# Two-layer decoder with gated recurrence, sink attention and product-key expert layers

A Trainium2 kernel in raw Bass, and a series of changes to it. Each change is traced through the code, then its result is given.

Weights arrive as a numbered stream of units: SP loads each into one of four `raw` slots, ACT writes its rounded part to `hi`, DVE or Pool writes the remainder to `lo`, and the tensor engine uses both. `raw_in`, `hi_ready`, `lo_ready` and `unit_done` count units, so every step must take each unit once and in order. The stages are `hgrn`, `peer(0)`, `attention` and `peer(1)`, each ending in a layer norm that updates `h_row`. In `peer`, each token block's choices are transposed on the tensor engine and copied out by ACT. DVE, Pool, ACT and the tensor engine then build the gates from one-hot products in 16 trips of 16 tokens, with `wk` and `acc` in PSUM.

## The inputs

The reference program's inputs, by name, type and shape:

~~~text
x: float32 [1, 256, 1024]
positions: int32 [1, 256]
hg_w_in: float32 [1, 1024, 4096]
hg_lb: float32 [2, 1024]
hg_norm_w: float32 [1, 1024]
hg_w_o: float32 [1, 1024, 1024]
sw_w_q: float32 [1, 1024, 1024]
sw_sinks: float32 [1, 16]
sw_w_o: float32 [1, 1024, 1024]
w_kv: float32 [1024, 512]
peer_w_q: float32 [2, 1024, 2048]
peer_sub_keys: float32 [2, 8, 2, 128, 128]
peer_u: float32 [2, 16384, 1024]
peer_v: float32 [2, 16384, 1024]
ln_mix_g: float32 [2, 1024]
ln_mix_b: float32 [2, 1024]
ln_ffn_g: float32 [2, 1024]
ln_ffn_b: float32 [2, 1024]
~~~

## The kernel

This version passes the check below. Parts that the changes do not touch are left out, as marked.

~~~python
from contextlib import ExitStack
import numpy as np
import concourse.bass as bass
from concourse import mybir
F32 = mybir.dt.float32
F32R = mybir.dt.float32r
BF16 = mybir.dt.bfloat16
I32 = mybir.dt.int32
U32 = mybir.dt.uint32
ALU = mybir.AluOpType
ACT = mybir.ActivationFunctionType
AX = mybir.AxisListType.X
P = 128
D = 1024
SEQ = 256
TB = SEQ // P
DC = D // P
HEADS = 8
CHUNK = 32
NCH = SEQ // CHUNK
CPB = P // CHUNK
QH = 16
KVH = 4
GRP = QH // KVH
HD = D // QH
ROPE = HD // 4
HALF = ROPE // 2
THETA = 500000.0
TOPK = 16
NKEYS = 128
NHC = 2 * HEADS
DEPTH = 2
ALPHA = (2.0 * DEPTH) ** 0.25
LN_EPS = 1e-5
RMS_EPS = 1e-6
LOWEST = -3.0e38
TWO_PI = 6.283185307179586
# ... lines 38 to 40 left out
PI_IN = 3.1415925
ROUND = 12582912.0
UNIT = 1024
RAW = 4
RING = 4
AHEAD = 2
U_F = 0
U_Q = U_F + DC
U_I = U_Q + DC
U_G = U_I + DC
# ... lines 51 to 53 left out
U_KV = U_EARLY0 + 2 * NKEYS
U_WQ = U_KV + DC // 2
U_O1 = U_WQ + DC
U_PQ1 = U_O1 + DC
U_EARLY1 = U_PQ1 + NHC
N_UNITS = U_EARLY1 + 2 * NKEYS
EARLY = 24
EARLY_EXP = 4
TILES_LOOP = 4
TRIPS = (NKEYS - EARLY - 4) // TILES_LOOP
U_PQ = (U_PQ0, U_PQ1)
U_EARLY = (U_EARLY0, U_EARLY1)
U_DOWN = tuple(u + EARLY for u in U_EARLY)
U_REST = tuple(u + 2 * EARLY for u in U_EARLY)
U_END = tuple(u + 2 * NKEYS for u in U_EARLY)
OH = 8
QT = 512 // NKEYS
GATE_TRIPS = SEQ // (4 * QT)
STOP_UNITS = {1: U_PQ0 + 4, 2: U_KV + 4, 3: U_PQ1 + 4}
def head_at(j):
    return 2 * (j % 2) + j // 2
class Chain:
    def __init__(self, eng, sem):
        self.eng, self.sem, self.n, self.more = eng, sem, 0, 0
    def __call__(self, ins):
        self.n += 1
        ins.then_inc(self.sem, 1)
        self.eng.wait_ge(self.sem, self.n + self.more)
    def enter(self, i, per_trip):
        self.start, self.per_trip, self.more = self.n, per_trip, i * per_trip
    def leave(self, trips):
        assert self.n - self.start == self.per_trip, (self.n - self.start, self.per_trip)
        self.n, self.more = self.start + self.per_trip * trips, 0
def build(nc, xT, positions, stream, keys, lb, norm_w, sinks, ln, out, stages=99):
    with ExitStack() as ctx:
        def sb(name, shape, dt=F32):
            return ctx.enter_context(nc.sbuf_tensor(name, shape, dt))
        def sem(name):
            return ctx.enter_context(nc.semaphore(name))
# ... lines 93 to 110 left out
        def overlaid(*groups):
            sizes = []
            keep = {}
            for g in groups:
                inner = ExitStack()
                for name, shape, dt in g:
                    keep[name] = inner.enter_context(nc.sbuf_tensor(name, shape, dt))
                sizes.append(sum(int(np.prod(s[1:])) * (2 if dt == BF16 else 4) for _, s, dt in g))
                inner.close()
            ctx.enter_context(nc.sbuf_tensor(f"room_{groups[0][0][0]}", [P, max(sizes) // 4], F32))
# ... lines 121 to 166 left out
        B = type("Big", (), big)
        h_row, ln_par = B.h_row, B.ln_par
        acc = ctx.enter_context(nc.psum_tensor("acc", [P, TB, D], F32))
        wk = ctx.enter_context(nc.psum_tensor("wk", [P, 4, 512], F32))
# ... lines 171 to 195 left out
        weighted_pool, weighted_act = sem("weighted_pool"), sem("weighted_act")
        gate_mm, gate_read, early_weighed = sem("gate_mm"), sem("gate_read"), sem("early_weighed")
        w_hi_ready = sem("w_hi_ready")
        act_ready, w_ready, tile_done = sem("act_ready"), sem("w_ready"), sem("tile_done")
        aq_read, akv_read, roped, a_turned, a_turn_read = (
            sem("aq_read"), sem("akv_read"), sem("roped"), sem("a_turned"), sem("a_turn_read"))
        logits, shifted, probs, p_turned, p_read, a_out, a_norm = (
# ... lines 203 to 205 left out
        block = ctx.enter_context(nc.Block())
        def split_hi(act, c, i=0):
            if type(i) is int and c + RING * i >= N_UNITS:
                return
            act.wait_ge(raw_in[c % RAW], 16 * (c // RAW + 1) + 16 * i)
            if type(i) is not int or c >= RING:
                act.wait_ge(unit_done, c - RING + 1 + RING * i)
            act.activation(hi[:, c % RING, :], raw[:, c % RAW, :], ACT.Copy).then_inc(hi_ready, 1)
        def split_lo(eng, c, i=0):
            if type(i) is int and c + RING * i >= N_UNITS:
                return
            eng.wait_ge(hi_ready, c + 1 + RING * i)
            eng.tensor_tensor(lo[:, c % RING, :], raw[:, c % RAW, :], hi[:, c % RING, :].bitcast(F32),
                              ALU.subtract).then_inc(lo_ready, 1)
        @block.sync
        def _(sp):
            n_units = N_UNITS if stages > 90 else STOP_UNITS.get(stages, N_UNITS)
            for c in range(RING):
                sp.dma_start(raw[:, c % RAW, :], stream[c]).then_inc(raw_in[c % RAW], 16)
                if c == 0:
                    xt_raw = B.o_row[:].rearrange("p a b -> p (a b)").rearrange("p (c t) -> p c t", c=DC)
                    for k in range(4):
                        sp.dma_start(xt_raw[:, 2 * k:2 * k + 2, :], xT[:, 2 * k:2 * k + 2, :]).then_inc(
                            xT_in[k], 16)
            with sp.Fori(1, n_units // RING) as i:
                for c in range(RING):
                    sp.wait_ge(lo_ready, c - RAW + 1 + RING * i)
                    sp.dma_start(raw[:, c % RAW, :], stream[bass.ds(c + RING * i, 1)].rearrange(
                        "o p f -> (o p) f")).then_inc(raw_in[c % RAW], 16)
            sp.wait_ge(row_ready, {1: 4, 2: 6, 3: 8}.get(stages, 10))
            sp.dma_start(out, h_row[:]).then_inc(stored, 16)
            sp.wait_ge(stored, 16)
        @block.gpsimd
        def _(pool):
            own = Chain(pool, pool_own)
# ... lines 241 to 261 left out
            pool.memset(B.att[:], 0.0).then_inc(consts, 1)
            pool.wait_ge(lo_ready, U_Q + AHEAD)
            with pool.Fori(0, (U_O0 - U_Q) // RING) as i:
                for c in range(RING):
                    split_lo(pool, U_Q + AHEAD + c, i)
            def weigh_onehots(l):
                def step(c, i):
                    n = 4 * GATE_TRIPS * l + c
                    pool.wait_ge(onehot1_ready, 2 * GATE_TRIPS * l + c // 2 + 1 + 2 * i)
                    if n >= 4 or type(i) is not int:
                        pool.wait_ge(gate_mm, n - 3 + 4 * i)
                    gate = gateT[:, bass.ds(4 * QT * i + QT * c, QT)]
                    pool.tensor_tensor(
                        weighted[:, c],
                        onehot1[:, c // 2, :, c % 2 * QT:(c % 2 + 1) * QT].rearrange("p k t -> p t k"),
                        gate.unsqueeze(2).broadcast_to([P, QT, NKEYS]), ALU.mult).then_inc(
                        weighted_pool, 1)
                pool.wait_ge(choice_read, TB * (l + 1))
                for c in range(3):
                    step(c, 0)
                with pool.Fori(1, GATE_TRIPS) as i:
                    for c in range(3):
                        step(c, i)
            for k in range(min(2 * DEPTH, stages)):
                if k % 2 == 0:
                    pool.wait_ge(unit_done, (U_O0, U_O1)[k // 2] + 1)
                    pool.dma_start(B.keys_t[:], keys[k // 2]).then_inc(keys_in, 16)
                else:
                    pool.wait_ge(unit_done, U_END[k // 2] - 8)
                for a in range(2):
                    pool.dma_start(ln_par[:, a, :], ln[k, a:a + 1, :].rearrange("a d -> (a d)")
                                   .partition_broadcast(P)).then_inc(par_in, 16)
                if k % 2 == 0 and stages > k + 1:
                    pool.wait_ge(lo_ready, U_PQ[k // 2] + AHEAD)
                    with pool.Fori(0, (NHC + EARLY) // RING) as i:
                        for c in range(RING):
# ... lines 298 to 308 left out
        def _(pe):
            def col_unit(c, i, bank, parts=None):
                pe.wait_ge(lo_ready, c + 1 + RING * i)
                s = c % RING
                for dc in range(DC):
                    if parts is not None and dc % 2 == 0:
                        pe.wait_ge(parts, dc // 2 + 1)
                    wh, wl = hi[:, s, dc * P:(dc + 1) * P], lo[:, s, dc * P:(dc + 1) * P]
                    o = wk[:, bank, 0:SEQ]
                    pe.matmul(o, wh, hT_hi[:, dc, :], start=(dc == 0), stop=False)
                    pe.matmul(o, wh, hT_lo[:, dc, :], start=False, stop=False)
                    last = pe.matmul(o, wl, hT_hi[:, dc, :], start=False, stop=(dc == DC - 1))
                last.then_inc(unit_done, 1)
            def residual(tb):
                t = slice(tb * P, (tb + 1) * P)
# ... lines 324 to 329 left out
            def row_unit(u, k, dsts, start=True, block0=None):
                pe.wait_ge(lo_ready, u + k + 1)
                s = (u + k) % RING
                for tb in range(TB):
# ... lines 334 to 342 left out
                    if tb == 0 and block0 is not None:
                        last.then_inc(block0, 1)
                last.then_inc(unit_done, 1)
            def row_units(u, dsts, start=True, block0=None):
                for k in range(4):
                    row_unit(u, k, dsts, start, block0 if k == 3 else None)
# ... lines 349 to 437 left out
            def choice_step(l, c, i):
                n = NHC * l + c
                if n >= 2 or type(i) is not int:
                    pe.wait_ge(q_ready, n - 1 + 4 * i)
                col_unit(U_PQ[l] + c, i, c % 2)
                if c >= 1:
                    scores(l, c - 1, i)
            def peer(l):
# ... lines 446 to 461 left out
                pe.wait_ge(sc_copied, NHC * (l + 1))
                for c in range(4):
                    col_unit(U_EARLY[l] + c, 0, c)
                with pe.Fori(1, EARLY // 4) as i:
                    for c in range(4):
                        pe.wait_ge(act_ready, NKEYS * l + c - 3 + 4 * i)
                        col_unit(U_EARLY[l] + c, i, c)
                pe.wait_ge(act_ready, NKEYS * l + EARLY)
                for tb in range(TB):
                    pe.wait_ge(choice_ready, TB * l + tb + 1)
                    for a, src in enumerate((B.gate[:, tb].rearrange("p h k -> p (h k)"),
                                             B.key_sel[:, tb, 0, :], B.key_sel[:, tb, 1, :])):
                        last = pe.transpose(wk[:, tb, a * P:(a + 1) * P], src, ident[:])
                    last.then_inc(choice_turned, 1)
                def gate_step(c, i):
                    n = 4 * GATE_TRIPS * l + c
                    pe.wait_ge(onehot2_ready, 2 * GATE_TRIPS * l + c // 2 + 1 + 2 * i)
                    if c < 3:
                        pe.wait_ge(weighted_pool, 3 * GATE_TRIPS * l + c + 1 + 3 * i)
                    else:
                        pe.wait_ge(weighted_act, GATE_TRIPS * l + 1 + i)
                    if n >= 4 or type(i) is not int:
                        pe.wait_ge(gate_read, n - 3 + 4 * i)
                        pe.wait_ge(early_weighed, 2 * GATE_TRIPS * l + c // 2 - 1 + 2 * i)
                    for b in range(QT):
                        last = pe.matmul(wk[:, c, b * P:(b + 1) * P], onehot2[:, c // 2, c % 2 * QT + b, :],
                                         weighted[:, c, b, :], start=True, stop=True)
                    last.then_inc(gate_mm, 1)
                pe.wait_ge(choice_read, TB * (l + 1))
                for c in range(4):
                    gate_step(c, 0)
                with pe.Fori(1, GATE_TRIPS) as i:
                    for c in range(4):
                        gate_step(c, i)
                def down(c, i, n, slot, final=False):
                    pe.wait_ge(lo_ready, c + 1 + RING * i)
                    pe.wait_ge(w_ready, NKEYS * l + n + 1)
                    s = c % RING
                    for tb in range(TB):
                        wh, wl = w_hi[:, slot, tb * P:(tb + 1) * P], w_lo[:, slot, tb * P:(tb + 1) * P]
                        for half in range(2):
                            f = slice(half * 512, (half + 1) * 512)
                            pe.matmul(acc[:, tb, f], wh, hi[:, s, f], start=False, stop=False,
                                      skip_group_check=True)
                            pe.matmul(acc[:, tb, f], wh, lo[:, s, f], start=False, stop=False,
                                      skip_group_check=True)
                            last = pe.matmul(acc[:, tb, f], wl, hi[:, s, f], start=False, stop=final,
                                             skip_group_check=True)
                        if tb == 0 and final:
                            last.then_inc(sum_block0, 1)
                    last.then_inc(unit_done, 1)
                with pe.Fori(0, EARLY // 4) as i:
                    for c in range(4):
                        down(U_DOWN[l] + c, i, c + 4 * i, c % 2)
                u = U_REST[l]
                pe.wait_ge(gate_read, 4 * GATE_TRIPS * (l + 1))
                pe.wait_ge(early_weighed, 2 * GATE_TRIPS * (l + 1))
                col_unit(u, 0, EARLY % 4)
                col_unit(u + 1, 0, (EARLY + 1) % 4)
                down(u + 2, 0, EARLY, 0)
                with pe.Fori(0, TRIPS) as i:
                    for b in range(TILES_LOOP):
                        n = EARLY + 1 + b
                        c = u + 3 + 2 * b
                        pe.wait_ge(act_ready, NKEYS * l + n - 2 + 4 * i)
                        col_unit(c, 2 * i, (n + 1) % 4)
                        down(c + 1, 2 * i, n + 4 * i, n % 2)
                c = U_END[l] - 5
                for n in (NKEYS - 3, NKEYS - 2):
                    pe.wait_ge(act_ready, NKEYS * l + n - 2)
                    col_unit(c, 0, (n + 1) % 4)
                    down(c + 1, 0, n, n % 2)
                    c += 2
                down(c, 0, NKEYS - 1, (NKEYS - 1) % 2, True)
            def attention():
                row_units(U_KV, [wk[:, tb, :] for tb in range(TB)])
                row_units(U_WQ, [acc[:, 0, tb * 512:(tb + 1) * 512] for tb in range(TB)])
                def turn_group(g, blocks):
                    bank = (g + 2) % 4
                    for b in range(4):
                        last = pe.transpose(wk[:, bank, b * P:(b + 1) * P], blocks[b], ident[:])
                    last.then_inc(a_turned, 1)
                pe.wait_ge(roped, 1)
                for tb in range(TB):
                    turn_group(tb, [B.k2_row[:, tb, b].rearrange("p r d -> p (r d)") for b in range(KVH)])
                row_units(U_WQ + 4, [acc[:, 1, tb * 512:(tb + 1) * 512] for tb in range(TB)])
                pe.wait_ge(akv_read, 1)
                for half in range(2):
                    for tb in range(TB):
                        g = TB * (1 + half) + tb
                        pe.wait_ge(roped, g)
                        if g >= 4:
                            pe.wait_ge(a_turn_read, g - 3)
                        turn_group(g, [B.q_row[:, tb, (4 * half + b) * P:(4 * half + b + 1) * P]
                                       for b in range(4)])
                def logit_step(n):
                    tb, kv = divmod(n, KVH)
                    if n == 0:
                        pe.wait_ge(a_turn_read, 4)
                        pe.wait_ge(aq_read, 2)
                    if n == 2:
                        pe.wait_ge(a_turn_read, 6)
                    if n >= 2:
                        pe.wait_ge(shifted, n - 1)
                    for j in range(GRP):
                        h = GRP * kv + head_at(j)
                        r = slice(h % 2 * HD, (h % 2 + 1) * HD)
                        lhs = B.aqT[r, h // 2, tb * P:(tb + 1) * P]
                        keys = slice(0, 2 * P) if tb else slice(0, P)
                        o = acc[:, n % 2, j * 256 + (0 if tb else P):(j + 1) * 256]
                        last = pe.matmul(o, lhs, B.k2T[r, kv, keys], start=True, stop=True)
                    last.then_inc(logits, 1)
# ... lines 574 to 598 left out
                for n in range(TB * KVH + 2):
# ... lines 600 to 606 left out
                    if n >= 2:
                        out_step(n - 2)
                pe.wait_ge(a_norm, TB * KVH)
                turn(3, B.ao_row)
                for g in range(2):
# ... lines 612 to 623 left out
        def _(act):
            own = Chain(act, act_own)
            def turn_step(n):
                for g in range(4):
                    tb, half = divmod(g, 2)
                    act.wait_ge(turned, 4 * n + g + 1)
                    act.activation(hT_hi[:, 4 * half:4 * half + 4, tb * P:(tb + 1) * P],
                                   wk[:, g, :].rearrange("p (b t) -> p b t", b=4),
                                   ACT.Copy).then_inc(turn_hi, 1)
            def norm_step(k):
                act.wait_ge(var_ready, k + 1)
                act.activation(rstd[:], rinv[:], ACT.Sqrt).then_inc(rstd_ready, 1)
            def hgrn():
                xt_raw = B.o_row[:].rearrange("p a b -> p (a b)").rearrange("p (c t) -> p c t", c=DC)
                split_hi(act, 0)
                for k in range(4):
                    act.wait_ge(xT_in[k], 16)
                    act.activation(hT_hi[:, 2 * k:2 * k + 2, :], xt_raw[:, 2 * k:2 * k + 2, :],
                                   ACT.Copy).then_inc(xT_hi_ready, 1)
                split_hi(act, 1)
                for c in range(DC):
                    split_hi(act, U_F + c + AHEAD)
                    act.wait_ge(unit_done, U_F + c + 1)
                    act.activation(B.fT[:, c, :], wk[:, c % 4, 0:SEQ], ACT.Sigmoid).then_inc(proj_read, 1)
                act.wait_ge(lb_shift, 1)
                act.activation(B.lb_t[:], B.lb_t[:], ACT.Exp).then_inc(lb_exp, 1)
                with act.Fori(0, 2) as i:
                    for c in range(4):
                        split_hi(act, U_Q + c + AHEAD, i)
                        act.wait_ge(unit_done, U_Q + c + 1 + RING * i)
                        act.activation(B.qT[:, bass.ds(4 * i + c, 1), :].rearrange("p o t -> p (o t)"),
                                       wk[:, c, 0:SEQ], ACT.Silu).then_inc(proj_read, 1)
                for g in range(2):
                    for k in range(4):
                        split_hi(act, U_I + 4 * g + k + AHEAD)
                    act.wait_ge(unit_done, U_I + 4 * g + 4)
                    act.activation(B.v_row[:, :, g * 512:(g + 1) * 512], wk[:, 2 * g:2 * g + 2, :],
                                   ACT.Copy).then_inc(row_read, 1)
                for g in range(4):
                    tb, half = divmod(g, 2)
                    act.wait_ge(kl_turned, g + 1)
                    act.activation(B.kl_row[:, tb, half * 512:(half + 1) * 512], wk[:, g, :],
                                   ACT.Copy).then_inc(kl_read, 1)
                for k in range(4):
                    split_hi(act, U_G + k + AHEAD)
                act.wait_ge(consts, 1)
                for a, scale in enumerate((0.0, 1.0, 0.0)):
                    last = act.activation(ident_pad[:, a, :], ident[:], ACT.Copy, scale=scale)
                last.then_inc(ident_ready, 1)
                act.wait_ge(angles, 1)
                act.activation(sin_t[:], B.red[:], ACT.Sin).then_inc(tables, 1)
                act.wait_ge(angles, 2)
                act.activation(cos_t[:], B.ang[:], ACT.Sin).then_inc(tables, 1)
                act.wait_ge(unit_done, U_G + 4)
                act.activation(B.g_row[:, :, 0:512], acc[:, :, 0:512], ACT.Silu).then_inc(row_read, 1)
                for k in range(2):
                    split_hi(act, U_G + 4 + k + AHEAD)
                for tb in range(TB):
                    act.wait_ge(o_sum, tb + 1)
                    act.activation(B.o_row[:, tb, :], acc[:, tb, :], ACT.Copy).then_inc(o_copied, 1)
                for k in range(2, 4):
                    split_hi(act, U_G + 4 + k + AHEAD)
                for tb in range(TB):
                    act.wait_ge(o_sq, tb + 1)
                    act.activation(B.ssq[:, tb, :], B.ssq[:, tb, :], ACT.Sqrt).then_inc(o_rms, 1)
                act.wait_ge(unit_done, U_G + 8)
                act.activation(B.g_row[:, :, 512:1024], wk[:, 0:2, :], ACT.Silu).then_inc(row_read, 1)
                turn_step(0)
                for u in range(U_O0, U_O0 + DC):
                    split_hi(act, u + AHEAD)
                norm_step(0)
                turn_step(1)
            def peer(l):
                def q_step(c, i):
                    n = NHC * l + c
                    act.wait_ge(unit_done, U_PQ[l] + c + 1 + RING * i)
                    if n >= 2 or type(i) is not int:
                        act.wait_ge(sc_ready, n - 1 + 4 * i)
                    act.activation(B.q_t[:, c % 2, :], wk[:, c % 2, 0:SEQ], ACT.Copy).then_inc(
                        q_ready, 1)
                def s_step(c, i):
                    n = NHC * l + c
                    act.wait_ge(sc_ready, n + 1 + 4 * i)
                    if n >= 2 or type(i) is not int:
                        act.wait_ge(sc_done, n - 1 + 4 * i)
                    act.activation(B.sc[:, c % 2].rearrange("p b k -> p (b k)"),
                                   wk[:, 2 + c % 2, 0:SEQ], ACT.Copy).then_inc(sc_copied, 1)
                for c in range(4):
                    split_hi(act, U_PQ[l] + c + AHEAD)
# ... lines 713 to 715 left out
                with act.Fori(1, 4) as i:
                    for c in range(4):
                        split_hi(act, U_PQ[l] + c + AHEAD, i)
                        if c == 0:
                            act.wait_ge(unit_done, U_PQ[l] + 1 + RING * i)
                            act.wait_ge(sc_ready, NHC * l - 1 + 4 * i)
                            act.activation(B.q_t[:, 0, :], wk[:, 0, 0:SEQ], ACT.Copy).then_inc(
                                q_ready, 1)
                            s_step(3, i - 1)
                        else:
                            q_step(c, i)
                            s_step(c - 1, i)
                s_step(3, 3)
                for tb, (first, last) in enumerate(((0, EARLY_EXP), (EARLY_EXP, EARLY // 4))):
                    with act.Fori(first, last) as i:
                        for c in range(4):
                            split_hi(act, U_EARLY[l] + c + AHEAD, i)
                            act.wait_ge(unit_done, U_EARLY[l] + c + 1 + RING * i)
                            act.activation(B.gates[:, bass.ds(4 * i + c, 1), :].rearrange(
                                "p o t -> p (o t)"), wk[:, c, 0:SEQ], ACT.Gelu).then_inc(act_ready, 1)
                    act.wait_ge(gate_in, TB * l + tb + 1)
                    act.activation(B.gate[:, tb], B.gate[:, tb], ACT.Exp).then_inc(gate_exp, 1)
                for tb in range(TB):
                    act.wait_ge(choice_turned, TB * l + tb + 1)
                    t = slice(tb * P, (tb + 1) * P)
                    act.activation(gateT[:, t], wk[:, tb, 0:P], ACT.Copy)
                    act.activation(key1T[:, t], wk[:, tb, P:2 * P], ACT.Copy)
                    act.activation(key2T[:, t], wk[:, tb, 2 * P:3 * P], ACT.Copy).then_inc(choice_read, 1)
                def gate_trip(i):
                    n = 4 * GATE_TRIPS * l
                    act.wait_ge(onehot1_ready, 2 * GATE_TRIPS * l + 2 + 2 * i)
                    if l > 0 or type(i) is not int:
                        act.wait_ge(gate_mm, n + 4 * i)
                    for b in range(QT):
                        last = act.activation(weighted[:, 3, b, :], onehot1[:, 1, :, QT + b], ACT.Copy,
                                              scale=gateT[:, bass.ds(4 * QT * i + 3 * QT + b, 1)])
                    last.then_inc(weighted_act, 1)
                    for c in range(4):
                        act.wait_ge(gate_mm, n + c + 1 + 4 * i)
                        act.activation(
                            B.gates[:, EARLY:, bass.ds(4 * QT * i + QT * c, QT)],
                            wk[:, c, :].rearrange("p (t k) -> p k t", t=QT)[:, EARLY:, :],
                            ACT.Copy).then_inc(gate_read, 1)
                gate_trip(0)
                with act.Fori(1, GATE_TRIPS) as i:
                    gate_trip(i)
                def gelu(n, i, c, ci):
                    act.wait_ge(unit_done, c + 1 + RING * ci)
                    act.wait_ge(w_ready, NKEYS * l + n - 1 + 4 * i)
                    act.activation(gelu_a[:, n % 2, :], wk[:, n % 4, 0:SEQ], ACT.Gelu).then_inc(
                        act_ready, 1)
                act.wait_ge(early_weighed, 2 * GATE_TRIPS * (l + 1))
                with act.Fori(0, EARLY // 4) as i:
                    for c in range(4):
                        act.wait_ge(unit_done, U_DOWN[l] + c - 1 + RING * i)
                        act.activation(w_hi[:, c % 2, :], B.gates[:, bass.ds(4 * i + c, 1), :].rearrange(
                            "p o t -> p (o t)"), ACT.Copy).then_inc(w_hi_ready, 1)
                        split_hi(act, U_DOWN[l] + c + AHEAD, i)
                u = U_REST[l]
                split_hi(act, u + 2)
                gelu(EARLY, 0, u, 0)
                split_hi(act, u + 3)
                split_hi(act, u + 4)
                with act.Fori(0, TRIPS) as i:
                    for b in range(TILES_LOOP):
                        n, c = EARLY + 1 + b, u + 3 + 2 * b
                        gelu(n, i, c - 2, 2 * i)
                        split_hi(act, c + 2, 2 * i)
                        split_hi(act, c + 3, 2 * i)
                c = U_END[l] - 5
                for n in range(NKEYS - 3, NKEYS):
                    gelu(n, 0, c - 2, 0)
                    split_hi(act, c + 2)
                    if n < NKEYS - 1:
                        split_hi(act, c + 3)
                    c += 2
                norm_step(2 * l + 1)
            def attention():
                for u in range(U_KV, U_KV + 4):
                    split_hi(act, u + AHEAD)
                act.wait_ge(unit_done, U_KV + 4)
                act.activation(B.kv_row[:, :, 0, :], wk[:, 0:2, 0:KVH * HD], ACT.Copy)
                act.activation(B.kv_row[:, :, 1, :], wk[:, 0:2, KVH * HD:], ACT.Copy,
                               scale=1.0 / ALPHA).then_inc(akv_read, 1)
                for half in range(2):
                    for k in range(4):
                        split_hi(act, U_WQ + 4 * half + k + AHEAD)
                    act.wait_ge(unit_done, U_WQ + 4 * half + 4)
                    act.activation(B.q_row[:, :, half * 512:(half + 1) * 512],
                                   acc[:, half, :].rearrange("p (b f) -> p b f", b=TB),
                                   ACT.Copy).then_inc(aq_read, 1)
                    if half == 0:
                        for tb in range(TB):
                            act.wait_ge(a_turned, tb + 1)
                            act.activation(B.k2T[:, :, tb * P:(tb + 1) * P],
                                           wk[:, 2 + tb, :].rearrange("p (b t) -> p b t", b=4),
                                           ACT.Copy).then_inc(a_turn_read, 1)
                for half in range(2):
                    for tb in range(TB):
                        g = TB * (1 + half) + tb
                        act.wait_ge(a_turned, g + 1)
                        act.activation(B.aqT[:, 4 * half:4 * half + 4, tb * P:(tb + 1) * P],
                                       wk[:, (g + 2) % 4, :].rearrange("p (b t) -> p b t", b=4),
                                       ACT.Copy).then_inc(a_turn_read, 1)
                for n in range(TB * KVH + 2):
                    if n >= 2:
                        m = n - 2
                        act.wait_ge(p_turned, m + 1)
                        if m >= 2:
                            act.wait_ge(a_out, m - 1)
                        w = wk[:, 0:2, :].rearrange("p a (g r t) -> p (a g) r t", g=2, r=2)
                        if m >= KVH:
                            act.activation(B.probT[:, m % 2], w, ACT.Copy).then_inc(p_read, 1)
                        else:
                            act.activation(B.probT[:, m % 2, :, 1, :], w[:, :, 1, :],
                                           ACT.Copy).then_inc(p_read, 1)
                    if n < TB * KVH:
                        first = 0 if n >= KVH else P
                        act.wait_ge(shifted, n + 1)
                        for j in range(GRP):
                            act.activation(B.prob[:, n % 2, j, first:], B.logit[:, n % 2, j, first:],
                                           ACT.Exp, bias=B.nmax[:, n % 2, j:j + 1],
                                           accum_out=B.rsum[:, n % 3, j:j + 1])
                        act.activation(B.sexp[:, n % 3, :], B.sexp[:, n % 3, :], ACT.Exp).then_inc(probs, 1)
                turn_step(3)
                for u in range(U_O1, U_O1 + DC):
                    split_hi(act, u + AHEAD)
                norm_step(2)
                turn_step(4)
            hgrn()
            if stages > 1:
                peer(0)
            if stages > 2:
                turn_step(2)
                attention()
            if stages > 3:
                peer(1)
        @block.vector
        def _(dve):
            own = Chain(dve, dve_own)
            def turn_step(n):
                for g in range(4):
                    tb, half = divmod(g, 2)
                    t = slice(tb * P, (tb + 1) * P)
                    dve.wait_ge(turn_hi, 4 * n + g + 1)
                    dve.tensor_tensor(hT_lo[:, 4 * half:4 * half + 4, t],
                                      wk[:, g, :].rearrange("p (b t) -> p b t", b=4),
                                      hT_hi[:, 4 * half:4 * half + 4, t].bitcast(F32),
                                      ALU.subtract).then_inc(turn_lo, 1)
            def layer_norm(k, u_last, u_half=None):
                def half_stats(tb, half):
                    return dve.bn_stats(stats[:, tb, half, :], acc[:, tb, half * 512:(half + 1) * 512])
                if u_half is not None:
                    dve.wait_ge(unit_done, u_half + 1)
                    for tb in range(TB):
                        half_stats(tb, 0)
                for tb in range(TB):
                    if tb == 0:
                        dve.wait_ge(sum_block0, k + 1)
                    else:
                        dve.wait_ge(unit_done, u_last + 1)
                    if u_half is None:
                        half_stats(tb, 0)
# ... lines 879 to 893 left out
                for tb in range(TB):
                    dve.scalar_tensor_tensor(h_row[:, tb, :], h_row[:, tb, :], rstd[:, tb:tb + 1],
                                             ln_par[:, 1, :], ALU.mult, ALU.add).then_inc(row_ready, 1)
            def hgrn():
                split_lo(dve, 0)
# ... lines 899 to 945 left out
                    def chunks(ap):
                        return ap.rearrange("p (n s) -> p n s", s=CHUNK)
# ... lines 948 to 979 left out
                def weigh_gate(half):
                    f = slice(half * 512, (half + 1) * 512)
                    dve.wait_ge(row_read, 3 + half)
                    return dve.scalar_tensor_tensor(
                        B.g_row[:, :, f], B.g_row[:, :, f], 1.0 / ALPHA,
                        B.norm_t[:, f].unsqueeze(1).broadcast_to([P, TB, 512]), ALU.mult, ALU.mult)
# ... lines 986 to 1010 left out
            def peer(l):
# ... lines 1012 to 1070 left out
                            B.pick[:].rearrange("p (h k) a -> p h k a", h=HEADS),
                            i4[:, :, c, :].unsqueeze(2).broadcast_to([P, HEADS, TOPK, TOPK]), ALU.mult))
                        own(dve.tensor_reduce(B.key_sel[:, tb, c, :], B.picked[:], AX, ALU.add))
                for tb in range(TB):
                    dve.wait_ge(gate_exp, TB * l + tb + 1)
                    own(dve.tensor_reduce(B.gsum[:, tb, :], B.gate[:, tb], AX, ALU.add))
                    own(dve.reciprocal(B.gsum[:, tb, :], B.gsum[:, tb, :]))
                    dve.scalar_tensor_tensor(B.gate[:, tb], B.gate[:, tb], 1.0 / ALPHA,
                                             B.gsum[:, tb, :].unsqueeze(2).broadcast_to([P, HEADS, TOPK]),
                                             ALU.mult, ALU.mult).then_inc(choice_ready, 1)
                dve.wait_ge(choice_read, TB * (l + 1))
                def weigh_early(c, i):
                    dve.wait_ge(gate_read, 4 * GATE_TRIPS * l + 2 * c + 2 + 4 * i)
                    t = bass.ds(4 * QT * i + 2 * QT * c, 2 * QT)
                    acts = B.gates[:, 0:EARLY, t]
                    dve.tensor_tensor(
                        acts, acts, wk[:, 2 * c:2 * c + 2, :].rearrange("p b (t k) -> p k (b t)", t=QT)[
                            :, 0:EARLY, :], ALU.mult).then_inc(early_weighed, 1)
                def onehot_step(c, i):
                    n = 4 * GATE_TRIPS * l + 2 * c
                    later = l > 0 or type(i) is not int
                    if later:
                        dve.wait_ge(weighted_pool, 3 * GATE_TRIPS * l - 1 + c + 3 * i)
                        if c == 1:
                            dve.wait_ge(weighted_act, GATE_TRIPS * l + i)
                    t = bass.ds(4 * QT * i + OH * c, OH)
                    dve.tensor_tensor(onehot1[:, c], iota_b[:],
                                      key1T[:, t].unsqueeze(1).broadcast_to([P, NKEYS, OH]),
                                      ALU.is_equal).then_inc(onehot1_ready, 1)
                    if later:
                        dve.wait_ge(gate_mm, n - 2 + 4 * i)
                    dve.tensor_tensor(onehot2[:, c], iota[:].unsqueeze(1).broadcast_to([P, OH, NKEYS]),
                                      key2T[:, t].unsqueeze(2).broadcast_to([P, OH, NKEYS]),
                                      ALU.is_equal).then_inc(onehot2_ready, 1)
                    if type(i) is not int:
                        weigh_early(c, i - 1)
                for c in range(2):
                    onehot_step(c, 0)
                with dve.Fori(1, GATE_TRIPS) as i:
                    for c in range(2):
                        onehot_step(c, i)
                for c in range(2):
                    weigh_early(c, GATE_TRIPS - 1)
                def weigh(n, i):
                    dve.wait_ge(act_ready, NKEYS * l + n + 1 + 4 * i)
                    dve.wait_ge(w_ready, NKEYS * l + n + 4 * i)
                    at = bass.ds(n + 4 * i, 1)
                    g = B.gates[:, at, :].rearrange("p o t -> p (o t)")
                    dve.tensor_tensor(w_full[:], gelu_a[:, n % 2, :], g, ALU.mult)
                    own(dve.tensor_tensor(w_hi[:, n % 2, :], gelu_a[:, n % 2, :], g, ALU.mult))
                    dve.tensor_tensor(w_lo[:, n % 2, :], w_full[:], w_hi[:, n % 2, :].bitcast(F32),
                                      ALU.subtract).then_inc(w_ready, 1)
                dve.wait_ge(lo_ready, U_DOWN[l] + AHEAD)
                with dve.Fori(0, EARLY // 4) as i:
                    for c in range(4):
# ... lines 1126 to 1131 left out
                split_lo(dve, u + 2)
                dve.wait_ge(unit_done, U_DOWN[l] + EARLY - 1)
                weigh(EARLY, 0)
                split_lo(dve, u + 3)
                split_lo(dve, u + 4)
                with dve.Fori(0, TRIPS) as i:
                    own.enter(i, TILES_LOOP)
                    for b in range(TILES_LOOP):
                        n, c = EARLY + 1 + b, u + 3 + 2 * b
                        dve.wait_ge(unit_done, c - 2 + 8 * i)
                        weigh(n, i)
                        split_lo(dve, c + 2, 2 * i)
# ... lines 1144 to 1146 left out
                for n in range(NKEYS - 3, NKEYS):
                    dve.wait_ge(unit_done, c - 2)
                    weigh(n, 0)
                    split_lo(dve, c + 2)
# ... lines 1151 to 1154 left out
            def attention():
                for u in range(U_KV, U_KV + 4):
                    split_lo(dve, u + AHEAD)
                def rope(v, tb):
                    n = v.shape[1]
                    c = cos_t[:, tb].unsqueeze(1).broadcast_to([P, n, HALF])
                    s = sin_t[:, tb].unsqueeze(1).broadcast_to([P, n, HALF])
# ... lines 1162 to 1168 left out
                dve.wait_ge(tables, 2)
                dve.wait_ge(akv_read, 1)
                for tb in range(TB):
                    k = B.kv_row[:, tb, 0, :].rearrange("p (h d) -> p h d", h=KVH)
                    own(rope(k, tb))
                    for r in range(2):
                        last = dve.tensor_copy(B.k2_row[:, tb, :, r, :], k)
                last.then_inc(roped, 1)
                for half in range(2):
                    for k in range(4):
                        split_lo(dve, U_WQ + 4 * half + k + AHEAD)
                    dve.wait_ge(aq_read, half + 1)
                    for tb in range(TB):
                        g = TB * (1 + half) + tb
                        rope(B.q_row[:, tb, half * 512:(half + 1) * 512].rearrange(
                            "p (h d) -> p h d", h=QH // 2), tb).then_inc(roped, 1)
                        dve.wait_ge(roped, g)
                def normalize(n):
                    tb, kv = divmod(n, KVH)
                    dve.wait_ge(a_out, n + 1)
# ... lines 1189 to 1236 left out
def col_blocks(w):
    return w.reshape(DC, P, -1, P).transpose(2, 1, 0, 3).reshape(-1, P, UNIT)
def row_blocks(w):
    return w.reshape(DC // 2, 2, P, -1, 512).transpose(3, 0, 2, 1, 4).reshape(-1, P, UNIT)
# ... lines 1241 to 1249 left out
def kernel(x, positions, hg_w_in, hg_lb, hg_norm_w, hg_w_o, sw_w_q, sw_sinks, sw_w_o, w_kv, peer_w_q,
# ... lines 1251 to 1274 left out
    args = [nc.dram_tensor(k, a.shape, mybir.dt.from_np(a.dtype), kind="ExternalInput").ap()
            for k, a in arrays.items()]
    out = nc.dram_tensor("out_dram", (P, TB, D), F32, kind="ExternalOutput").ap()
# ... lines 1278 to 1281 left out
~~~

## The check

Each version is built for the chip and then run in the instruction-level simulator with its race detector on. The run must end, and the outputs must be finite and agree with the reference within bounds. A version can fail by a data race (a PSUM bank conflict among them), a semaphore race, a deadlock, NaN or inf, wrong values, a read of memory that it has not written, or a refusal by the build. The simulator fills memory that was never written with NaN and refuses most reads of bytes that still belong to an earlier tile.

## Change 1, to the kernel above

~~~diff
--- before.py
+++ after.py
@@ -770,25 +770,20 @@
                         act.wait_ge(unit_done, U_DOWN[l] + c - 1 + RING * i)
                         act.activation(w_hi[:, c % 2, :], B.gates[:, bass.ds(4 * i + c, 1), :].rearrange(
                             "p o t -> p (o t)"), ACT.Copy).then_inc(w_hi_ready, 1)
-                        split_hi(act, U_DOWN[l] + c + AHEAD, i)
-                u = U_REST[l]
-                split_hi(act, u + 2)
-                gelu(EARLY, 0, u, 0)
-                split_hi(act, u + 3)
-                split_hi(act, u + 4)
+                        split_hi(act, U_DOWN[l] + c + 1, i)
+                split_hi(act, U_REST[l] + 1)
                 with act.Fori(0, TRIPS) as i:
                     for b in range(TILES_LOOP):
-                        n, c = EARLY + 1 + b, u + 3 + 2 * b
+                        n, c = EARLY + b, U_REST[l] + 2 * b
                         gelu(n, i, c - 2, 2 * i)
                         split_hi(act, c + 2, 2 * i)
                         split_hi(act, c + 3, 2 * i)
-                c = U_END[l] - 5
-                for n in range(NKEYS - 3, NKEYS):
+                for n in range(NKEYS - 4, NKEYS):
+                    c = U_REST[l] + 2 * (n - EARLY)
                     gelu(n, 0, c - 2, 0)
                     split_hi(act, c + 2)
                     if n < NKEYS - 1:
                         split_hi(act, c + 3)
-                    c += 2
                 norm_step(2 * l + 1)
             def attention():
                 for u in range(U_KV, U_KV + 4):
@@ -843,13 +838,10 @@
                 norm_step(2)
                 turn_step(4)
             hgrn()
-            if stages > 1:
-                peer(0)
-            if stages > 2:
-                turn_step(2)
-                attention()
-            if stages > 3:
-                peer(1)
+            peer(0)
+            turn_step(2)
+            attention()
+            peer(1)
         @block.vector
         def _(dve):
             own = Chain(dve, dve_own)
~~~

The change starts ACT's `split_hi` sequence in the down loop one unit earlier, folds the first and last `gelu` steps into re-indexed loops, and drops the `stages` tests there. Two things are to be checked: whether `split_hi` still takes every unit exactly once and in order through to `attention`, and whether the `unit_done` count awaited in `gelu` covers the `col_unit` filling the `wk` bank it reads.

ACT's early loop, six trips of `split_hi(act, U_EARLY[l] + c + AHEAD, i)`, ends at unit `U_EARLY[l] + 25`, which is `U_DOWN[l] + 1`. The new `split_hi(act, U_DOWN[l] + c + 1, i)` begins with that same unit. SP refills its `raw` slot with unit `U_DOWN[l] + 5` once `lo_ready` reaches `U_DOWN[l] + 2`, which is the count once the first pass over unit `U_DOWN[l] + 1` is complete. The second `split_hi` waits for a `raw_in` count that the old load already met, and for `unit_done` at `U_DOWN[l] - 2`. Neither orders its read of `raw` against the refill, so the two race. At the far end the tail stops at `U_END[l]`, and unit `U_KV + 1` is never split.

The tensor engine fills the bank of tile 24 with unit `U_REST[l]`, finished at `unit_done` `U_REST[l] + 1`. The first `gelu` now awaits `U_REST[l] - 1`, so it may read `wk` too soon. That second fault is met later, because the repeated split stands in the down loop, ahead of every such `gelu`.

Verdict: it fails with a data race.

Result: the version failed with a data race.

~~~text
RaceCondition: Single-core race (core 0)
READ(raw) without proper synchronization with prior op WRITE(raw) that updates raw_in1 to 352, but this READ only waited on raw_in1 >= 336. The prior op is SDMA packets on HWDGE queue of SP (qSPDynamicHW) engines 0,1,2,3,4,5,6,7,8,9,10,11,12,13,14,15 (#89 on engine 0).
Prior Instruction I-84 :  SP DMACopy out=[dt.float32@raw_set+1024:[[4096, 128], [1, 1024]], R64[SP_bcreg0_lo:SP_bcreg0_hi]] in=[dt.float32@stream_dram_set:R[SP_tmp_82][[1024, 128], [1, 1024]], R64[SP_bcreg0_lo:SP_bcreg0_hi]] queue=qSPDynamicHW mode=Copy oob_is_err=True cce_op=AluOpType.bypass single_packet=False ant_dge_precooked=True  update:S[raw_in1]+=16
[cut]
~~~

## Change 2, to the kernel above

~~~diff
--- before.py
+++ after.py
@@ -196,7 +196,7 @@
         weighted_pool, weighted_act = sem("weighted_pool"), sem("weighted_act")
         gate_mm, gate_read, early_weighed = sem("gate_mm"), sem("gate_read"), sem("early_weighed")
         w_hi_ready = sem("w_hi_ready")
-        act_ready, w_ready, tile_done = sem("act_ready"), sem("w_ready"), sem("tile_done")
+        act_ready, w_ready = sem("act_ready"), sem("w_ready")
         aq_read, akv_read, roped, a_turned, a_turn_read = (
             sem("aq_read"), sem("akv_read"), sem("roped"), sem("a_turned"), sem("a_turn_read"))
         logits, shifted, probs, p_turned, p_read, a_out, a_norm = (
@@ -219,7 +219,6 @@
                               ALU.subtract).then_inc(lo_ready, 1)
         @block.sync
         def _(sp):
-            n_units = N_UNITS if stages > 90 else STOP_UNITS.get(stages, N_UNITS)
             for c in range(RING):
                 sp.dma_start(raw[:, c % RAW, :], stream[c]).then_inc(raw_in[c % RAW], 16)
                 if c == 0:
@@ -227,14 +226,15 @@
                     for k in range(4):
                         sp.dma_start(xt_raw[:, 2 * k:2 * k + 2, :], xT[:, 2 * k:2 * k + 2, :]).then_inc(
                             xT_in[k], 16)
-            with sp.Fori(1, n_units // RING) as i:
+            with sp.Fori(1, N_UNITS // RING) as i:
                 for c in range(RING):
                     sp.wait_ge(lo_ready, c - RAW + 1 + RING * i)
                     sp.dma_start(raw[:, c % RAW, :], stream[bass.ds(c + RING * i, 1)].rearrange(
                         "o p f -> (o p) f")).then_inc(raw_in[c % RAW], 16)
-            sp.wait_ge(row_ready, {1: 4, 2: 6, 3: 8}.get(stages, 10))
-            sp.dma_start(out, h_row[:]).then_inc(stored, 16)
-            sp.wait_ge(stored, 16)
+            for tb in range(TB):
+                sp.wait_ge(row_ready, TB * (2 * DEPTH) + tb + 1)
+                sp.dma_start(out[:, tb, :], h_row[:, tb, :]).then_inc(stored, 16)
+            sp.wait_ge(stored, 16 * TB)
         @block.gpsimd
         def _(pool):
             own = Chain(pool, pool_own)
~~~

The change removes `tile_done` and the `stages` handling from the sync engine, and stores `out` as one DMA per token block instead of one for all of `h_row`. Two things are to be checked: whether each `row_ready` threshold is reached only after the last layer norm has written that block of `h_row`, and whether the final wait on `stored` covers the full completion of both stores.

The norm's closing loop runs `dve.scalar_tensor_tensor(h_row[:, tb, :], ...` with one `row_ready` increment per block, block 0 first. The removed table gave 4, 6, 8 and then 10 for one to four stages, so two increments precede the first norm and each norm adds two. The last norm owns 9 and 10. `TB * (2 * DEPTH) + tb + 1` is 9 for block 0 and 10 for block 1. The Trainium skill's PSUM page calls VectorE's queue strict FIFO, so count 9 belongs to block 0's final write, and the instruction behind it writes block 1 only.

Each store adds 16 to `stored`, and SP waits for `16 * TB`, which is 32. The skill's DMA page says that engines post their increments independently and that two DMAs on one semaphore mix their counts. A wait for 16 could pass with both stores partial, but 32 is the sum of both and needs every increment of each.

With `stages=99` the old `n_units` was `N_UNITS`, so the load loop keeps its trips.

Verdict: it passes the check.

Result: the version passed the check.

## Change 3, to the kernel above

~~~diff
--- before.py
+++ after.py
@@ -535,32 +535,25 @@
                 down(c, 0, NKEYS - 1, (NKEYS - 1) % 2, True)
             def attention():
                 row_units(U_KV, [wk[:, tb, :] for tb in range(TB)])
-                row_units(U_WQ, [acc[:, 0, tb * 512:(tb + 1) * 512] for tb in range(TB)])
-                def turn_group(g, blocks):
-                    bank = (g + 2) % 4
-                    for b in range(4):
-                        last = pe.transpose(wk[:, bank, b * P:(b + 1) * P], blocks[b], ident[:])
-                    last.then_inc(a_turned, 1)
-                pe.wait_ge(roped, 1)
-                for tb in range(TB):
-                    turn_group(tb, [B.k2_row[:, tb, b].rearrange("p r d -> p (r d)") for b in range(KVH)])
-                row_units(U_WQ + 4, [acc[:, 1, tb * 512:(tb + 1) * 512] for tb in range(TB)])
-                pe.wait_ge(akv_read, 1)
-                for half in range(2):
-                    for tb in range(TB):
-                        g = TB * (1 + half) + tb
-                        pe.wait_ge(roped, g)
+                for g in range(2):
+                    if g == 1:
+                        pe.wait_ge(akv_read, 1)
+                    row_units(U_WQ + 4 * g, [wk[:, 2 - 2 * g + tb, :] for tb in range(TB)])
+                pe.wait_ge(aq_read, 2)
+                for tb in range(TB):
+                    pe.wait_ge(roped, tb + 1)
+                    for half in range(3):
+                        g = 3 * tb + half
                         if g >= 4:
                             pe.wait_ge(a_turn_read, g - 3)
-                        turn_group(g, [B.q_row[:, tb, (4 * half + b) * P:(4 * half + b + 1) * P]
-                                       for b in range(4)])
+                        for b in range(4):
+                            src = (B.q_row[:, tb, (4 * half + b) * P:(4 * half + b + 1) * P] if half < 2
+                                   else B.k2_row[:, tb, b].rearrange("p r d -> p (r d)"))
+                            last = pe.transpose(wk[:, g % 4, b * P:(b + 1) * P], src, ident[:])
+                        last.then_inc(a_turned, 1)
+                pe.wait_ge(a_turn_read, 6)
                 def logit_step(n):
                     tb, kv = divmod(n, KVH)
-                    if n == 0:
-                        pe.wait_ge(a_turn_read, 4)
-                        pe.wait_ge(aq_read, 2)
-                    if n == 2:
-                        pe.wait_ge(a_turn_read, 6)
                     if n >= 2:
                         pe.wait_ge(shifted, n - 1)
                     for j in range(GRP):
@@ -797,25 +790,19 @@
                 act.activation(B.kv_row[:, :, 0, :], wk[:, 0:2, 0:KVH * HD], ACT.Copy)
                 act.activation(B.kv_row[:, :, 1, :], wk[:, 0:2, KVH * HD:], ACT.Copy,
                                scale=1.0 / ALPHA).then_inc(akv_read, 1)
-                for half in range(2):
+                for g in range(2):
                     for k in range(4):
-                        split_hi(act, U_WQ + 4 * half + k + AHEAD)
-                    act.wait_ge(unit_done, U_WQ + 4 * half + 4)
-                    act.activation(B.q_row[:, :, half * 512:(half + 1) * 512],
-                                   acc[:, half, :].rearrange("p (b f) -> p b f", b=TB),
-                                   ACT.Copy).then_inc(aq_read, 1)
-                    if half == 0:
-                        for tb in range(TB):
-                            act.wait_ge(a_turned, tb + 1)
-                            act.activation(B.k2T[:, :, tb * P:(tb + 1) * P],
-                                           wk[:, 2 + tb, :].rearrange("p (b t) -> p b t", b=4),
-                                           ACT.Copy).then_inc(a_turn_read, 1)
-                for half in range(2):
-                    for tb in range(TB):
-                        g = TB * (1 + half) + tb
+                        split_hi(act, U_WQ + 4 * g + k + AHEAD)
+                    act.wait_ge(unit_done, U_WQ + 4 * g + 4)
+                    act.activation(B.q_row[:, :, g * 512:(g + 1) * 512],
+                                   wk[:, 2 - 2 * g:4 - 2 * g, :], ACT.Copy).then_inc(aq_read, 1)
+                for tb in range(TB):
+                    for half in range(3):
+                        g = 3 * tb + half
                         act.wait_ge(a_turned, g + 1)
-                        act.activation(B.aqT[:, 4 * half:4 * half + 4, tb * P:(tb + 1) * P],
-                                       wk[:, (g + 2) % 4, :].rearrange("p (b t) -> p b t", b=4),
+                        dst = (B.aqT[:, 4 * half:4 * half + 4, tb * P:(tb + 1) * P] if half < 2
+                               else B.k2T[:, :, tb * P:(tb + 1) * P])
+                        act.activation(dst, wk[:, g % 4, :].rearrange("p (b t) -> p b t", b=4),
                                        ACT.Copy).then_inc(a_turn_read, 1)
                 for n in range(TB * KVH + 2):
                     if n >= 2:
~~~

The change sends the query projection to `wk` instead of `acc` and regroups the query and key transposes by token block, on the tensor engine and ACT. Two things are to be checked: whether each `roped` wait covers every rotation of the `q_row` and `k2_row` parts then transposed, and whether each `wk` bank is rewritten only after ACT has read its previous contents.

DVE's loops stay as they were. They raise `roped` to 1 when both blocks of `k2_row` are written, to 2 and 3 for columns 0 to 511 of `q_row` blocks 0 and 1, and to 4 and 5 for columns 512 to 1023. The tensor engine now runs `pe.wait_ge(roped, tb + 1)`, so block 0 awaits 1 and then transposes all 1024 columns. Columns 0 to 511 are ordered by another path: `row_unit` for unit `U_WQ + 7` needs a `lo_ready` that DVE gives after its first two rotations. Columns 512 to 1023 have no such path. `aq_read` at 2 releases both engines, and DVE's in-place rotation overwrites those columns with no wait against the transposes that read them. That is a data race on `q_row`.

The key and value projection fills `wk` banks 0 and 1; the query halves fill banks 2 and 3, then 0 and 1 after `pe.wait_ge(akv_read, 1)`. Groups 0 to 3 follow `pe.wait_ge(aq_read, 2)`, and groups 4 and 5 await `a_turn_read` 1 and 2. Each bank is rewritten after its read.

Verdict: it fails with a data race.

Result: the version failed with a data race.

~~~text
RaceCondition: Single-core race (core 0)
WRITE(q_row) without proper synchronization with prior op READ(q_row) which is PE instruction #6379, but this WRITE is only synchronized with PE instructions through #6374.
Prior Instruction I-2438 :  PE Matmult out=[dt.float32@wk_set+512:[[2048, 128], [1, 128]]] in=[dt.float32@ident_set:[[128, 128], [1, 128]], dt.float32@q_row_set+512:[[2048, 128], [1, 128]]] start_tensor_calc=True stop_tensor_calc=True is_transpose=True tile_size=(128, 128) tile_position=(0, 0) 
Current Instruction I-6743 : DVE TensorTensor wait:S[dve_own]>=269 out=[dt.float32@q_row_set+512:[[2048, 128], [64, 8], [1, 8]]] in=[dt.float32@rt_set:[[512, 128], [1, 64]], dt.float32@rt_set+128:[[512, 128], [1, 64]]] op=AluOpType.subtract 
~~~

## Change 4, to the kernel above

~~~diff
--- before.py
+++ after.py
@@ -1078,7 +1078,6 @@
                     dve.scalar_tensor_tensor(B.gate[:, tb], B.gate[:, tb], 1.0 / ALPHA,
                                              B.gsum[:, tb, :].unsqueeze(2).broadcast_to([P, HEADS, TOPK]),
                                              ALU.mult, ALU.mult).then_inc(choice_ready, 1)
-                dve.wait_ge(choice_read, TB * (l + 1))
                 def weigh_early(c, i):
                     dve.wait_ge(gate_read, 4 * GATE_TRIPS * l + 2 * c + 2 + 4 * i)
                     t = bass.ds(4 * QT * i + 2 * QT * c, 2 * QT)
@@ -1104,9 +1103,14 @@
                                       ALU.is_equal).then_inc(onehot2_ready, 1)
                     if type(i) is not int:
                         weigh_early(c, i - 1)
+                dve.wait_ge(choice_read, TB * l + 1)
                 for c in range(2):
                     onehot_step(c, 0)
-                with dve.Fori(1, GATE_TRIPS) as i:
+                with dve.Fori(1, GATE_TRIPS // TB) as i:
+                    for c in range(2):
+                        onehot_step(c, i)
+                dve.wait_ge(choice_read, TB * l + 2)
+                with dve.Fori(GATE_TRIPS // TB, GATE_TRIPS) as i:
                     for c in range(2):
                         onehot_step(c, i)
                 for c in range(2):
~~~

The change lets DVE start `onehot_step` after the first `choice_read` increment of a layer and splits its loop, awaiting the second increment halfway. Two things are to be checked: whether every `key1T` and `key2T` column read before the second wait belongs to the first token block, and whether the second `choice_read` increment can arrive without depending on anything DVE issues after the first wait.

`QT` is 512 // 128 = 4 and `GATE_TRIPS` is 256 // 16 = 16, so `GATE_TRIPS // TB` is 8. `onehot_step` reads eight columns of `key1T` and `key2T` from 16 * i + 8 * c. Trips 0 to 7 therefore end at 112 + 8 + 8 = 128, exactly the columns that ACT copies for block 0 ahead of its first `choice_read` increment. Trips 8 to 15 read columns 128 to 255, behind the second wait. The index runs on through both loops, so the `weighted_pool`, `weighted_act` and `gate_mm` counts stay in step.

The second increment comes from ACT after `choice_turned` reaches `TB * l + 2`. The tensor engine raises that after `choice_ready` reaches `TB * l + 2`, and DVE issues both `choice_ready` increments in the loop above the new wait. The tensor engine turns both blocks before any `gate_step`, and ACT copies both before any `gate_trip`. No link needs a one-hot, so a DVE stalled in trips 1 to 7 cannot hold the increment back. Pool and the tensor engine then pass their own `choice_read` waits and feed it.

Verdict: it passes the check.

Result: the version passed the check.

## Change 5, to the kernel above

~~~diff
--- before.py
+++ after.py
@@ -276,10 +276,14 @@
                         onehot1[:, c // 2, :, c % 2 * QT:(c % 2 + 1) * QT].rearrange("p k t -> p t k"),
                         gate.unsqueeze(2).broadcast_to([P, QT, NKEYS]), ALU.mult).then_inc(
                         weighted_pool, 1)
-                pool.wait_ge(choice_read, TB * (l + 1))
+                pool.wait_ge(choice_read, TB * l + 1)
                 for c in range(3):
                     step(c, 0)
-                with pool.Fori(1, GATE_TRIPS) as i:
+                with pool.Fori(1, GATE_TRIPS // TB) as i:
+                    for c in range(3):
+                        step(c, i)
+                pool.wait_ge(choice_read, TB * l + 2)
+                with pool.Fori(GATE_TRIPS // TB, GATE_TRIPS) as i:
                     for c in range(3):
                         step(c, i)
             for k in range(min(2 * DEPTH, stages)):
~~~

The change lets Pool begin `weigh_onehots` after the first `choice_read` increment of a layer and splits its loop in two, awaiting the second increment in between. Two things are to be checked: whether every `gateT` column read before the second wait belongs to the first token block, and whether the `onehot1_ready` and `gate_mm` waits in `step` still guard `onehot1` and `weighted` across both loops.

Pool's `step` reads `QT` = 4 columns of `gateT` from 16 * i + 4 * c, with c from 0 to 2. `GATE_TRIPS` is 16, so the first loop ends with trip 7, whose last column is 112 + 8 + 3 = 123. ACT's block 0 copies fill columns 0 to 127 ahead of the first increment. Trip 8 starts at column 128, behind `pool.wait_ge(choice_read, TB * l + 2)`. ACT raises that count from the tensor engine's transposes, which await DVE's `choice_ready`; no link needs one of Pool's `step` calls, so the wait is met. DVE writes a layer's one-hots only after both increments, so each `step` is also held by its `onehot1_ready` wait.

Each `step` awaits `onehot1_ready` at `2 * GATE_TRIPS * l + c // 2 + 1 + 2 * i`, the write of half `c // 2` in trip i. DVE rewrites that half only behind `weighted_pool`, counted three per trip. For `weighted`, the tensor engine's read of slot c in trip i - 1 raises `gate_mm` to 64 * l + c + 1 + 4 * (i - 1), which equals the awaited `n - 3 + 4 * i`. The index passes from 7 to 8 between the loops with no trip lost or repeated, so both counts stay exact.

Verdict: it passes the check.

Result: the version passed the check.
